# Reworked start of the block kernel: input loads on two DMA queues, broadcast norm gain, hand-ordered V/forget projection of the first two row tiles, later loads of the small constants

A Trainium2 kernel in Tile, reviewed for correctness before it was run.

## The reference

~~~python
import math
import jax, jax.numpy as jnp
from jax import lax
import numpy as np
D_MODEL = 1024
BATCH = 1
SEQ = 1024
DEPTH = 1
CHUNK = 64
N_ATTN_HEADS = 8
HEAD_DIM = 64
ATTN_WIDTH = N_ATTN_HEADS * HEAD_DIM
CONV_GROUPS = 8
CONV_WIDTH_CH = 512
CONV_K = 3
Q_BLOCK = 128
FFN_HIDDEN = int(math.ceil(8 * D_MODEL / 3 / 256) * 256)
RMS_EPS = 1e-6
_COLS = [ATTN_WIDTH, ATTN_WIDTH, ATTN_WIDTH, N_ATTN_HEADS,
         CONV_WIDTH_CH, CONV_WIDTH_CH, CONV_WIDTH_CH,
         D_MODEL, D_MODEL]
IN_COLS = sum(_COLS)
_SPLITS = list(np.cumsum(_COLS)[:-1])
kernel_name = "hybrid_shortconv_fox_sandwich_block"
def rmsnorm(x, g):
    xf = x.astype(jnp.float32)
    y = xf * lax.rsqrt(jnp.mean(xf * xf, axis=-1, keepdims=True) + RMS_EPS)
    return (y * g.astype(jnp.float32)).astype(x.dtype)
def causal_depthwise_conv(z, w):
    c = z.shape[-1]
    return lax.conv_general_dilated(
        z, w[:, None, :].astype(z.dtype), window_strides=(1,),
        padding=[(CONV_K - 1, 0)], dimension_numbers=("NWC", "WIO", "NWC"),
        feature_group_count=c)
def forgetting_attention(q, k, v, logf):
    s_len = q.shape[1]
    scale = 1.0 / math.sqrt(q.shape[-1])
    c = jnp.cumsum(logf, axis=1).transpose(0, 2, 1)
    outs = []
    for s0 in range(0, s_len, Q_BLOCK):
        s1 = s0 + Q_BLOCK
        logits = jnp.einsum("bqhd,bkhd->bhqk", q[:, s0:s1], k[:, :s1],
                            preferred_element_type=jnp.float32) * scale
        logits = logits + c[:, :, s0:s1, None] - c[:, :, None, :s1]
        qpos = jnp.arange(s0, s1)[:, None]
        kpos = jnp.arange(s1)[None, :]
        logits = jnp.where(kpos <= qpos, logits, -jnp.inf)
        p = jax.nn.softmax(logits, axis=-1)
        outs.append(jnp.einsum("bhqk,bkhd->bqhd", p.astype(v.dtype), v[:, :s1]))
    return jnp.concatenate(outs, axis=1)
def mixer(h, w_in, b_f, conv_w, w_branch, w_out):
    bsz, s_len, _ = h.shape
    proj = jnp.einsum("bsd,dn->bsn", h, w_in)
    q, k, v, f_logit, g_b, g_c, hc, gate_conv, gate_attn = jnp.split(proj, _SPLITS, axis=-1)
    ya = g_b * causal_depthwise_conv(g_c * hc, conv_w)
    shp = (bsz, s_len, N_ATTN_HEADS, HEAD_DIM)
    logf = jax.nn.log_sigmoid(f_logit.astype(jnp.float32) + b_f.astype(jnp.float32))
    yb = forgetting_attention(q.reshape(shp), k.reshape(shp), v.reshape(shp), logf)
    yb = yb.reshape(bsz, s_len, ATTN_WIDTH)
    ya_d = jnp.einsum("bsc,cd->bsd", ya, w_branch[0])
    yb_d = jnp.einsum("bsc,cd->bsd", yb, w_branch[1])
    merged = jax.nn.sigmoid(gate_conv) * ya_d + jax.nn.sigmoid(gate_attn) * yb_d
    return jnp.einsum("bsd,de->bse", merged, w_out)
def swiglu(h, w_gate_up, w_down):
    gu = jnp.einsum("bsd,df->bsf", h, w_gate_up)
    g, u = jnp.split(gu, 2, axis=-1)
    return jnp.einsum("bsf,fd->bsd", jax.nn.silu(g) * u, w_down)
def setup_inputs(seed: int = 0) -> dict:
    key = jax.random.key(seed)
    ks = jax.random.split(key, 12)
    f32 = jnp.float32
    def nrm(k, shape, fan_in):
        return jax.random.normal(k, shape, f32) * (fan_in ** -0.5)
    def gain(k):
        return 1.0 + 0.05 * jax.random.normal(k, (DEPTH, D_MODEL), f32)
    return {
        "x": jax.random.normal(ks[0], (BATCH, SEQ, D_MODEL), f32),
        "norm_mix_pre": gain(ks[1]),
        "norm_mix_post": gain(ks[2]),
        "w_in": nrm(ks[3], (DEPTH, D_MODEL, IN_COLS), D_MODEL),
        "b_f": 2.0 + 0.5 * jax.random.normal(ks[4], (DEPTH, N_ATTN_HEADS), f32),
        "conv_w": nrm(ks[5], (DEPTH, CONV_K, CONV_WIDTH_CH), CONV_K),
        "w_branch": nrm(ks[6], (DEPTH, 2, ATTN_WIDTH, D_MODEL), ATTN_WIDTH),
        "w_out": nrm(ks[7], (DEPTH, D_MODEL, D_MODEL), D_MODEL),
        "norm_ffn_pre": gain(ks[8]),
        "norm_ffn_post": gain(ks[9]),
        "w_gate_up": nrm(ks[10], (DEPTH, D_MODEL, 2 * FFN_HIDDEN), D_MODEL),
        "w_down": nrm(ks[11], (DEPTH, FFN_HIDDEN, D_MODEL), FFN_HIDDEN),
    }
def reference(x, norm_mix_pre, norm_mix_post, w_in, b_f, conv_w, w_branch, w_out,
              norm_ffn_pre, norm_ffn_post, w_gate_up, w_down):
    for l in range(DEPTH):
        h = rmsnorm(x, norm_mix_pre[l])
        m = mixer(h, w_in[l], b_f[l], conv_w[l], w_branch[l], w_out[l])
        x = x + rmsnorm(m, norm_mix_post[l])
        h = rmsnorm(x, norm_ffn_pre[l])
        f = swiglu(h, w_gate_up[l], w_down[l])
        x = x + rmsnorm(f, norm_ffn_post[l])
    return x
_drawn_inputs = setup_inputs
def setup_inputs(seed=0):
    import zlib
    import numpy as np
    out = dict(_drawn_inputs(seed))
    spreads = {}
    factors = {}
    for name, (base, spread) in spreads.items():
        noise = np.random.default_rng([zlib.crc32(name.encode()), seed]).standard_normal(out[name].shape)
        drawn = base * np.exp(spread * noise) if base else spread * noise
        out[name] = __import__('jax').numpy.asarray(drawn.astype(out[name].dtype))
    for name, factor in factors.items():
        out[name] = (out[name] * factor).astype(out[name].dtype)
    return out
~~~

## The kernel before

This version passed the check below.

Parts that the change does not touch are left out, as marked.

~~~python
from collections import defaultdict, deque
from contextlib import ExitStack
from types import SimpleNamespace
import concourse.bass as bass
import concourse.tile as tile
from concourse import mybir
from concourse.masks import make_identity, make_upper_triangular
from concourse._compat import with_exitstack
F32 = mybir.dt.float32
F32R = mybir.dt.float32r
AF = mybir.ActivationFunctionType
ALU = mybir.AluOpType
PSUM = bass.MemoryType.PSUM
DRAM = bass.MemoryType.DRAM
P = 128
S = 1024
D = 1024
KT = D // P
ST = S // P
NC = 512
H = 8
HD = 64
AW = 512
FH = 2816
NF = FH // P
NK = NF // 2
NG = (NK + 1) // 2
EPS = 1e-6
BIG = 1e30
C_Q, C_K, C_V = 0, 512, 1024
C_GB, C_GC, C_HC = 1544, 2056, 2568
C_GATE_C, C_GATE_A = 3080, 4104
VF = AW + H
HV = VF // 2
TAIL = 4
NPRE = 11
B11, B21, B22, T1, T2, T3, T4 = range(7)
@with_exitstack
def block_kernel(
    ctx: ExitStack,
    tc: tile.TileContext,
    x: bass.AP,
    norm_mix_pre: bass.AP,
    norm_mix_post: bass.AP,
    w_in: bass.AP,
    b_f: bass.AP,
    conv_w: bass.AP,
    w_branch: bass.AP,
    w_out: bass.AP,
# ... lines 50 to 54 left out
):
    n1, n2 = slice(0, NC), slice(NC, S)
    engines = ("tensor", "vector", "scalar", "gpsimd", "sync")
    strict = [()]
    class InOrder:
        def __init__(self, name):
            self.name, self.engine = name, getattr(bass_nc, name)
        def __getattr__(self, name):
            def call(*args, **kw):
                ins = getattr(self.engine, name)(*args, **kw)
                if self.name in strict[0] and ins is not None:
                    tc.keep_in_program_order(ins)
                return ins
# ... lines 68 to 73 left out
    o2d = out[0]
    win = w_in[0]
    wout_d = w_out[0]
    wgu = w_gate_up[0]
    wdn = w_down[0]
    def pool(name, bufs=1, side="left", space=None):
        kw = dict(name=name, bufs=bufs)
        if space is not DRAM:
            kw["reuse_waits"] = "tile"
        if space is not None:
            kw["space"] = space
        else:
            kw["side"] = side
        stack = ExitStack()
        ctx.callback(stack.close)
        return stack.enter_context(tc.tile_pool(**kw)), stack.close
    def f32(ap):
        return ap.bitcast(F32)
    def add(o, a, b):
        nc.vector.tensor_tensor(o, a, b, op=ALU.add)
    def sub(o, a, b):
        nc.vector.tensor_tensor(o, a, b, op=ALU.subtract)
    def mul(o, a, b):
        nc.vector.tensor_tensor(o, a, b, op=ALU.mult)
    def pinned(call, *names):
        was, strict[0] = strict[0], names
        call()
        strict[0] = was
    def copy(o, a):
        nc.scalar.activation(o, a, AF.Copy)
    def split(hi, lo, src):
        copy(hi, src)
        sub(lo, src, f32(hi))
    def mm3(ps, a, b, start, stop, **kw):
        ah, al = a
        bh, bl = b
        nc.tensor.matmul(ps, ah, bh, start=start, stop=False, **kw)
        nc.tensor.matmul(ps, ah, bl, start=False, stop=False, **kw)
        nc.tensor.matmul(ps, al, bh, start=False, stop=stop, **kw)
    cpool, _ = pool("const")
    stat, _ = pool("stat", 4, side="right")
    stat.tile([P, 56], F32, name="pad", bufs=1)
    dpool, _ = pool("dram", space=DRAM)
    c_dram = dpool.tile([H, S], F32, name="c_dram")
    v_dram = dpool.tile([S, AW], F32, name="v_dram")
    x2_dram = dpool.tile([S, D], F32, name="x2_dram")
    qk_dram = [dpool.tile([2, P, S], F32, name=f"qk_dram{j}") for j in range(4)]
    ya_dram = [dpool.tile([P, S], F32, name=f"ya_dram{m}") for m in range(4)]
    a_dram = {
        o: [dpool.tile([2, P, NC], F32, name=f"a_dram{o}{g}") for g in range(NG)]
        for o in ("A11", "A12", "A22", "S1", "S2", "S3", "S4")
    }
    pre_dram = [dpool.tile([2, P, NC], F32, name=f"pre_dram{f}") for f in range(NPRE)]
    ri_dram = [dpool.tile([2, S], F32, name=f"ri_dram{j}") for j in range(4)]
    wo_dram = dpool.tile([4, 4, P, 2, NC], F32, name="wo_dram")
    sg_dram = [dpool.tile([2, P, S], F32, name=f"sg_dram{d}") for d in range(8)]
    cw = cpool.tile([P, 4, 4], F32, name="cw")[:, :3, :]
    bf = cpool.tile([P, 2 * H], F32, name="bf")[:, :H]
    ff = cpool.tile([P, ST, H], F32, name="ff")
    ident = cpool.tile([P, P], F32, name="ident")
    make_identity(bass_nc, ident)
    tri = cpool.tile([P, P], F32, name="tri")
    make_upper_triangular(bass_nc, tri)
    ones = cpool.tile([P, P], F32, name="ones")
    nc.vector.memset(ones, 1.0)
    mask = cpool.tile([P, P], F32, name="mask")
    nc.gpsimd.dma_start(bf, b_f[0].partition_broadcast(P))
    def bcast_row(row, p, **kw):
        g = p.tile([P, row.shape[-1]], F32, **kw)
        nc.sync.dma_start(g, row.partition_broadcast(P))
        return g
    def st_tile(name, w=1):
        return stat.tile([P, w], F32, tag=name, name=name)
    def rms_scale(ssq, rest=None, tile_=st_tile, w=1):
        va, sq, r0 = (tile_(n, w) for n in ("va", "sq", "r0"))
        eps = EPS if rest is None else rest
        nc.vector.tensor_scalar(va, ssq, 1.0 / D, eps, op0=ALU.mult, op1=ALU.add)
        if rest is None:
            nc.scalar.activation(sq, va, AF.Sqrt)
        else:
            nc.scalar.activation(sq, ssq, AF.Sqrt, scale=1.0 / D, bias=rest)
        nc.vector.reciprocal(r0, sq)
        t0, r1 = (tile_(n, w) for n in ("t0", "r1"))
        if w == 1:
            nc.vector.scalar_tensor_tensor(t0, r0, va, r0, op0=ALU.mult, op1=ALU.mult)
        else:
            mul(t0, r0, va)
            mul(t0, t0, r0)
        nc.vector.tensor_scalar(t0, t0, -0.5, 1.5, op0=ALU.mult, op1=ALU.add)
        mul(r1, r0, t0)
        return r1
    zp, z_close = pool("z", side="right")
    def z_tile(name, dt=F32, w=S):
        return zp.tile([P, S], dt, tag="z", name=name, bufs=2)[:, :w]
    h_pool, h_close = pool("h1", side="right")
    def h_pair(name, shape):
        return [h_pool.tile(shape, F32R, name=f"{name}{t}") for t in "hl"]
    hB11 = h_pair("hB11", [P, 4, NC])
    hT12 = h_pair("hT12", [P, 2, 4, NC])
    hB21 = h_pair("hB21", [P, 4, NC])
    hT34 = h_pair("hT34", [P, 2, 4, NC])
    hB22 = h_pair("hB22", [P, 4, NC])
    ax, ax_close = pool("ax", side="right")
    ap, ap_close = pool("a")
    ap.tile([P, 32], F32, name="pad")
    av, av_close = pool("av")
    ah, ah_close = pool("ah")
    psa, psa_close = pool("psa", 4, space=PSUM)
    def load_x(st):
        xt = ax.tile([P, D], F32, tag="x", name="xt", bufs=3)
        nc.sync.dma_start(xt, x2d[st * P : (st + 1) * P, :])
        return xt
    wrs = []
    def vf_tile(tag="vf", dt=F32):
        return ap.tile([P, VF + 8], dt, tag=tag, name=tag, bufs=6)[:, :VF]
    def load_wv():
        k = len(wrs)
        wr = ax.tile([P, VF], F32, tag="wr", name="wr", bufs=4) if k < 4 else vf_tile()
        nc.sync.dma_start(wr, win[k * P : (k + 1) * P, C_V : C_V + VF])
        wrs.append(wr)
    strict[0] = engines
    xq = deque([load_x(0)])
    grow = ap.tile([P, D], F32, tag="hn", name="grow", bufs=2)[0:1, :]
    nc.sync.dma_start(grow, norm_mix_pre)
    for _ in range(4):
        load_wv()
    xq.append(load_x(1))
    for _ in range(4):
        load_wv()
    xq.append(load_x(2))
    warm = st_tile("warm")
    nc.scalar.activation(warm, ones[:, 0:1], AF.Sqrt)
    wvh, wvl = (
        av.tile([P, KT, 2, HV + 12], F32R, name=n)[:, :, :, :HV] for n in ("wvh", "wvl")
    )
    gm = ax.tile([P, D], F32, name="gm")
    spin = psa.tile([P, 4, P], F32, tag="mm", name="spin")
    gmp = psa.tile([P, 2, NC], F32, tag="pv", name="gmp", bufs=2)
    def turns(n):
        for _ in range(n):
            nc.tensor.transpose(spin[:, 0, :], ident, ident)
    turns(10)
    for n in range(2):
        nc.tensor.matmul(
            gmp[:, n, :], ones[0:1, :], grow[:, n * NC : (n + 1) * NC], start=True, stop=True
        )
    turns(14)
    def split_wv(k, halves="hl"):
        wr = wrs[k].rearrange("p (n c) -> p n c", n=2)
        if "h" in halves:
            copy(wvh[:, k], wr)
        if "l" in halves:
            sub(wvl[:, k], wr, f32(wvh[:, k]))
    def norm_sum(st):
        xt = xq.popleft()
        hn = ap.tile([P, D], F32, tag="hn", name="hn", bufs=2)
        ssq = st_tile("ssq")
        nc.scalar.activation(hn, xt, AF.Square, accum_out=ssq)
        return xt, hn, ssq
    def norm_rest(st, xt, hn, rs):
        for n in range(2) if st == 0 else (None,):
            c = slice(0, D) if n is None else (n1, n2)[n]
            nc.vector.scalar_tensor_tensor(
                hn[:, c], xt[:, c], rs, gm[:, c] if n is None else gmp[:, n, :],
                op0=ALU.mult, op1=ALU.mult,
            )
        if st + 3 < ST:
            xq.append(load_x(st + 3))
        return hn
    def norm(st):
        xt, hn, ssq = norm_sum(st)
        return norm_rest(st, xt, hn, rms_scale(ssq))
    hraw = None
    def turn(st, hn):
        nonlocal hraw
        sl = st % 4
        ss = slice(sl * P, (sl + 1) * P)
        tps = []
        for q in range(2):
            tp = psa.tile([P, 4, P], F32, tag="mm", name="tp")
            for k in range(4):
                kt = 4 * q + k
                nc.tensor.transpose(tp[:, k, :], hn[:, kt * P : (kt + 1) * P], ident)
            tps.append(tp)
        if st < 4:
            if hraw is None:
                hraw = ah.tile([P, KT, NC], F32, name="hraw")
            ops = []
            for q, hb_ in enumerate((hB11, hB21)):
                hh, hl = (t[:, :, ss] for t in hb_)
                if st == 0:
                    copy(hh, tps[q])
                    split_wv(q + 2, "h")
                    sub(hl, tps[q], f32(hh))
                    split_wv(q + 2, "l")
                else:
                    split(hh, hl, tps[q])
                ops.append((hh, hl))
            def rest():
                for q in range(2):
                    copy(hraw[:, 4 * q : 4 * q + 4, ss], tps[q])
            return ops, rest
        b12, b12h, b12l = (
            vf_tile(dt=dt)[:, :NC].rearrange("p (a b) -> p a b", b=P) for dt in (F32, F32R, F32R)
        )
        split(b12h, b12l, tps[0])
        bot = [t[:, :, ss] for t in hB22]
        split(*bot, tps[1])
        copy(b12, tps[0])
        def rest():
            t12, t34 = (
                z_tile(n).rearrange("p (t k s) -> p t k s", t=2, k=4) for n in ("t12", "t34")
            )
            sub(t12[:, 0], b12, hraw[:, 0:4, ss])
            sub(t12[:, 1], tps[1], t12[:, 0])
            sub(t34[:, 0], tps[1], b12)
            sub(t34[:, 1], hraw[:, 4:8, ss], t12[:, 1])
            split(*(t[:, :, :, ss] for t in hT12), t12)
            split(*(t[:, :, :, ss] for t in hT34), t34)
        return [(b12h, b12l), bot], rest
    def w0_tiles():
        return [
            w0.tile([P, KT, P], dt, tag=n, name=n, bufs=1)
            for n, dt in (("r0", F32), ("h0", F32R), ("l0", F32R))
        ]
    def v_tile(st, ops):
        pv = psa.tile([P, 2, NC], F32, tag="pv", name="pv", bufs=2)
        for k in range(KT):
            src = ops[k // 4]
            for n in range(2):
                mm3(
                    pv[:, n, :HV],
                    (src[0][:, k % 4, :], src[1][:, k % 4, :]),
                    (wvh[:, k, n, :], wvl[:, k, n, :]),
                    k == 0,
                    k == KT - 1,
                )
        vs = av.tile([P, VF + 8], F32, tag="vs", name="vs", bufs=2)[:, :VF]
        copy(vs.rearrange("p (n c) -> p n c", n=2), pv[:, :, :HV])
        nc.gpsimd.dma_start(v_dram[st * P : (st + 1) * P, :], vs[:, :AW])
        add(ff[:, st, :], vs[:, AW:VF], bf)
    xt0, hn0, ssq0 = norm_sum(0)
    rs0 = rms_scale(ssq0)
    for k in range(2):
        split_wv(k, "h")
    norm_rest(0, xt0, hn0, rs0)
    for k in range(2):
        split_wv(k, "l")
    cur = turn(0, hn0)
    split_wv(4)
    one = norm_sum(1)
    split_wv(5)
    for n in range(2):
        copy(gm[:, n * NC : (n + 1) * NC], gmp[:, n, :])
    rs1 = rms_scale(one[2])
    split_wv(6)
    hn = norm_rest(1, *one[:2], rs1)
    split_wv(7)
    sub(mask, tri, ident)
    nc.vector.tensor_scalar(mask, mask, BIG, None, op0=ALU.mult)
    strict[0] = ("vector", "scalar")
    for st in range(ST):
        ops, rest = cur
        if st + 1 < ST:
            cur = turn(st + 1, hn)
        if st + 2 < ST:
            hn = norm(st + 2)
        if st + 3 == ST:
            ax_close()
            w0, w0_close = pool("w0", side="right")
            r0, h0, l0 = w0_tiles()
            nc.sync.dma_start(r0, win[:, C_Q : C_Q + P].rearrange("(k p) m -> p k m", p=P))
            split(h0, l0, r0)
        v_tile(st, ops)
        rest()
        strict[0] = ()
    ah_close()
# ... lines 351 to 358 left out
    def wtile(tag, bufs, dt=F32, shape=(P, KT, P)):
        return wpool.tile(list(shape), dt, tag=tag, name=tag, bufs=bufs)
# ... lines 361 to 374 left out
    LO, UP = slice(0, 4), slice(4, 8)
    def prep_first(src1, there=None):
        if there is None:
            r1 = raw_t()
            nc.sync.dma_start(r1, kmaj(src1))
            h1, l1 = hi_t(), lo_t()
            split(h1, l1, r1)
        else:
            r1, h1, l1 = there
        return dict(A11=(h1[:, LO], l1[:, LO]), A12=(h1[:, UP], l1[:, UP])), r1
    def prep_rest(src2, r1, behind=False):
        r2 = raw_t()
        nc.sync.dma_start(r2, kmaj(src2))
        a11, a12, a21, a22 = r1[:, LO], r1[:, UP], r2[:, LO], r2[:, UP]
        sx = wtile("sx", 1)
        s2, s3 = sx[:, LO], sx[:, UP]
        (pinned if behind else lambda call, _: call())(lambda: sub(s3, a11, a21), "vector")
        s1 = a21
        add(s1, a21, a22)
        sub(s2, s1, a11)
        hx, lx = hi_t(), lo_t()
        split(hx, lx, sx)
        h2, l2 = hi_t(), lo_t()
        split(h2, l2, r2)
        s4 = s4_t()
        sub(s4, a12, s2)
        h4, l4 = s4h_t(), s4l_t()
        split(h4, l4, s4)
        return dict(
            S2=(hx[:, LO], lx[:, LO]), S3=(hx[:, UP], lx[:, UP]),
            S1=(h2[:, LO], l2[:, LO]), A22=(h2[:, UP], l2[:, UP]),
# ... lines 406 to 410 left out
    def prep_rest_alone(src1, src2):
        r1 = raw_t()
        nc.sync.dma_start(r1, kmaj(src1))
        return prep_rest(src2, r1, True)
    def bank(psp, name):
        return psp.tile([P, NC], F32, tag="mm", name=name)
    def prod(ps, w, b, first):
        (ah, al), (bh, bl) = w, b
        kw = {} if first else dict(skip_group_check=True)
        for k in range(4):
            mm3(
                ps,
                (ah[:, k, :], al[:, k, :]),
                (bh[:, k, :], bl[:, k, :]),
                first and k == 0,
                k == 3,
                **kw,
            )
    def t_(tmp, name):
        return tmp.tile([P, NC], F32, tag=name, name=name)
    def strassen_firsts(ws, hb, psp, tmp):
        b1s = [bank(psp, "b1") for _ in ws]
        p1s = [t_(tmp, "c21") for _ in ws]
        for w, b1, p1 in zip(ws, b1s, p1s):
            prod(b1, w["A11"], hb[B11], True)
            copy(p1, b1)
        for w, b1 in zip(ws, b1s):
            prod(b1, w["A12"], hb[B21], False)
        return list(zip(b1s, p1s))
    def strassen(w, hb, psp, tmp, p1=None, mid=None):
        b1 = None
        if p1 is None:
            b1 = bank(psp, "b1")
            prod(b1, w["A11"], hb[B11], True)
            p1 = t_(tmp, "c21")
            copy(p1, b1)
        b2, b3 = bank(psp, "b2"), bank(psp, "b3")
        prod(b2, w["S2"], hb[T2], True)
        c12 = t_(tmp, "c12")
        add(c12, p1, b2)
        prod(b3, w["S1"], hb[T1], True)
        c22 = t_(tmp, "c22")
        add(c22, p1, b3)
        if b1 is not None:
            prod(b1, w["A12"], hb[B21], False)
        prod(b2, w["S3"], hb[T3], False)
        add(c22, c22, b2)
        if mid is not None:
            mid()
        prod(b3, w["S4"], hb[B22], False)
        add(c12, c12, b3)
        prod(b2, w["A22"], hb[T4], False)
        c21 = p1
        add(c21, p1, b2)
        return b1, c12, c21, c22
    class Pairs:
# ... lines 467 to 470 left out
        def more(self):
            if self.srcs and len(self.q) < 2:
                self.q.append(self.prep(*self.srcs.popleft()))
        def get(self, more=True):
            while more and len(self.q) < 2 and self.srcs:
                self.more()
            return self.q.popleft()
# ... lines 478 to 481 left out
    def wcols(c0):
        return win[:, c0 : c0 + P]
    jobs = [("qk", j, C_Q + j * P, C_K + j * P) for j in range(4)]
    for m in (0, 2):
        for i in (m, m + 1):
            jobs.append(("z", i, C_GC + i * P, C_HC + i * P))
        jobs.append(("gb", m, C_GB + m * P, C_GB + (m + 1) * P))
    jobs += [("gate", d, C_GATE_C + d * P, C_GATE_A + d * P) for d in range(8)]
    pairs = Pairs([(wcols(a), wcols(b)) for _, _, a, b in jobs[2:]])
    nc.sync.dma_start(cw, conv_w[0].rearrange("t (c p) -> p t c", p=P))
    def forget_sums():
        tmp = s4_t().rearrange("p a b -> p (a b)").rearrange("p (n s h) -> n p s h", n=8, s=ST)
        names = ["na", "ea", "u1", "ln", "d1", "ru", "logf", "pre"]
        def ft(name):
            return tmp[names.index(name)]
        na = ft("na")
        nc.vector.scalar_tensor_tensor(na, ff, -1.0, ff, op0=ALU.mult, op1=ALU.min)
        ea = ft("ea")
        nc.scalar.activation(ea, na, AF.Exp)
# ... lines 501 to 505 left out
        nc.vector.tensor_scalar(d1, u1, -1.0, None, op0=ALU.add)
        sub(d1, ea, d1)
        ru = ft("ru")
        nc.vector.reciprocal(ru, u1)
        mul(d1, d1, ru)
        add(ln, ln, d1)
        logf = ft("logf")
        nc.vector.scalar_tensor_tensor(logf, ff, 0.0, ln, op0=ALU.min, op1=ALU.subtract)
        pre = ft("pre")
        nc.gpsimd.memset(pre[:, 0, :], 0.0)
        for st in range(1, ST):
            add(pre[:, st, :], pre[:, st - 1, :], logf[:, st - 1, :])
        return logf, pre
    def forget_store(logf, pre):
        cps = bank(psm, "cps")[:, : ST * H].rearrange("p (s h) -> p s h", s=ST)
        nc.tensor.matmul(cps, tri, logf, start=True, stop=False)
        nc.tensor.matmul(cps, ones, pre, start=False, stop=True)
        cs_ = t0_.tile([P, H, ST], F32, name="cs_")
        nc.vector.tensor_copy(cs_, cps.rearrange("p s h -> p h s"))
        ctp = bank(psm, "ctp")[:, :P]
        nc.tensor.transpose(ctp[: H * ST, :], cs_.rearrange("p h s -> p (h s)"), ident)
        cT = t0_.tile([H * ST, P], F32, name="cT")
        nc.vector.tensor_copy(cT, ctp[: H * ST, :])
        nc.gpsimd.dma_start(c_dram.rearrange("h (s p) -> (h s) p", p=P), cT)
    def cb_of(j, e, again=False):
        key = j, e, again
        if key not in cbs:
            p = t1 if j % 2 and not again else t0_
            cbs[key] = bcast_row(c_dram[2 * j + e], p, tag="cb", name="cb", bufs=2)
        return cbs[key]
# ... lines 536 to 545 left out
    def split_q(j, c):
        qq, (qh, ql, _, _) = qks[j][0], stacks[j]
        nc.scalar.activation(qh[:, c], qq[:, c], AF.Copy, scale=-0.125)
        return lambda: nc.vector.scalar_tensor_tensor(
            ql[:, c], qq[:, c], -0.125, f32(qh[:, c]), op0=ALU.mult, op1=ALU.subtract
        )
    def split_k(j, c):
        _, _, kh, kl = stacks[j]
        copy(kh[:, c], f32(kl[:, c]))
        if c.stop == S:
            return lambda: sub(kl, f32(kl), f32(kh))
    def load_v(j):
        if j:
            t = t1.tile([P, ST, P], F32, tag="v", name="v", bufs=2)
        else:
            t = z_tile("v0").rearrange("p (s c) -> p s c", c=P)
        nc.sync.dma_start(
            t, v_dram[:, j * P : (j + 1) * P].rearrange("(s p) c -> p s c", p=P)
        )
        vs_[j] = t
    def qk(j, i):
# ... lines 567 to 569 left out
        sps = [pss.tile([P, 2, NC], F32, tag="S", name="sp", bufs=2) for _ in range(1 + wide)]
        parts = [(0, n // 2), (n // 2, n)] if wide else [(0, n)]
        qi = slice(i * P, (i + 1) * P)
        for b, (k0, k1) in enumerate(parts):
            for x, (q_, k_) in enumerate(((qh, kh), (qh, kl), (ql, kh))):
                for e in range(2):
                    r = slice(e * HD, (e + 1) * HD)
                    out_ = sps[e][:, b] if wide else sps[0][:, e]
                    nc.tensor.matmul(
                        out_[:, : k1 - k0], q_[r, qi], k_[r, k0:k1],
                        start=(x == 0), stop=(x == 2),
# ... lines 581 to 587 left out
    def row_of(j, i, e):
        return cb_of(j, e, j == 3 and i > 3)
    def mask_of(t, i):
        j = steps[t][0]
        for e in range(2):
            c = row_of(j, i, e)[:, i * P : (i + 1) * P]
            nc.gpsimd.tensor_tensor(c, c, mask, op=ALU.add)
    def p_tile(t, e):
        if (t, e) not in ps_:
            if t == 1:
                ps_[t, e] = flat(wtile("sx", 1) if e else raw_t())
            else:
                ps_[t, e] = (t1 if t % 2 else t0_).tile([P, S], F32, tag="p", name="pt", bufs=2)
# ... lines 601 to 629 left out
    def turn_bank(t, e, half, engine):
# ... lines 631 to 634 left out
        if (t, e) not in ptTs:
            ptTs[t, e] = (
                t1.tile([P, ST, P], F32, tag="pT", name="ptT", bufs=4)
# ... lines 638 to 640 left out
        tps = pss.tile([P, 4, P], F32, tag="T", name="tps", bufs=2)
        for k in ks:
            nc.tensor.transpose(
                tps[:, k - ks[0], :], ps_[t, e][:, k * P : (k + 1) * P], ident
            )
        o, a = ptTs[t, e][:, ks[0] : ks[-1] + 1, :], tps[:, : len(ks), :]
        def drain():
            if engine == "ACT":
                copy(o, a)
            else:
                nc.vector.tensor_copy(o, a)
# ... lines 652 to 654 left out
    NU = len(steps)
    sps, nms, ps_, ptTs = {}, {}, {}, {}
    def step_qk(t):
        j, rows_ = steps[t]
        if j not in rsums:
            rsums[j] = t0_.tile([P, 4 * ST], F32, tag="rsum", name="rsum", bufs=2)[:, : 2 * ST]
        for i in rows_:
            sps[t, i] = qk(j, i)
    def last_pair(w):
        ma, mb = (pst.tile([P, NC], F32, tag=t, name=t) for t in ("ma", "mb"))
        def pr(ps, a, b, first):
            prod(ps, w[a], h1b[b], first)
        c21, c12, c22, c11 = (t_(pp, n) for n in ("c21", "c12", "c22", "so"))
        all_ = slice(0, S)
        mask_of(0, 7)
        nc.scalar.activation(warm, ones[:, 0:1], AF.Exp)
        pr(ma, "A11", B11, True)
        copy(c21, ma)
        pr(mb, "A12", B21, True)
        qk_tiles(0)
        lows = split_q(0, all_), split_k(0, all_)
        add(c11, c21, mb)
        for low in lows:
            low()
        load_v(0)
        pr(ma, "S2", T2, True)
        add(c12, c21, ma)
        pr(mb, "S1", T1, True)
        add(c22, c21, mb)
        step_qk(0)
# ... lines 685 to 688 left out
        mask_of(1, 6)
        pr(ma, "S3", T3, False)
        add(c22, c22, ma)
        pr(mb, "S4", B22, False)
        add(c12, c12, mb)
        step_qk(1)
        drains = [turn_bank(0, 0, half, eng) for half, eng in ((0, "ACT"), (1, "DVE"))]
        for d in drains:
            d()
        row_max(1, 6, 0)
        expo(1, 6, 0)
        row_max(1, 6, 1)
        pr(ma, "A22", T4, False)
        add(c21, c21, ma)
        drains = [turn_bank(0, 1, half, eng) for half, eng in ((0, "ACT"), (1, "DVE"))]
        for d in drains:
            d()
# ... lines 706 to 708 left out
    def wo_load(n):
        k, c = divmod(n, 4)
        r, h, l = w0_tiles()
        for slot, (row, half) in enumerate(((k, 1), (k, 0), (4 + k, 0), (4 + k, 1))):
            c0 = half * NC + c * P
            pinned(
                lambda: nc.sync.dma_start(
                    r[:, slot], wout_d[row * P : (row + 1) * P, c0 : c0 + P]
                ),
                "sync",
            )
        def cut():
            for o, a, b in ((4, 0, 1), (5, 3, 4), (6, 3, 0), (7, 2, 5)):
                sub(r[:, o], r[:, a], r[:, b])
            split(h[:, 4:], l[:, 4:], r[:, 4:])
        def store():
            for hl, t in enumerate((h, l)):
                nc.scalar.dma_start(
                    wo_dram[:, k, :, hl, c * P : (c + 1) * P].rearrange("o p m -> p o m"),
                    f32(t[:, 4:]),
                )
        return cut, store
    side = {}
    def do(f, *args):
        return lambda: f(*args)
    zts = {}
    h1b = [hB11, hB21, hB22]
    for hh, hl in (hT12, hT34):
        h1b += [(hh[:, b], hl[:, b]) for b in range(2)]
    for ij, (kind, j, _, _) in enumerate(jobs):
        mid = None
        if ij in side:
            cut, store = side.pop(ij)
            mid = do(pinned, cut, "vector", "scalar")
        if ij == 2:
            logf_pre = forget_sums()
        if ij == 4:
            forget_store(*logf_pre)
        if ij < 2:
            if ij == 0:
                r1 = raw_t()
                nc.sync.dma_start(r1, kmaj(wcols(jobs[1][2])))
                t0_.tile([P, S], F32, tag="p", name="room", bufs=2)
                h1, l1 = (
                    kblk(t0_.tile([P, S], F32R, tag="cb", name=n, bufs=2)) for n in ("h1", "l1")
                )
                split(h1, l1, r1)
                heads = [prep_first(None, t) for t in ((r0, h0, l0), (r1, h1, l1))]
                for _ in range(2):
                    bank(psm, "spare")
                strict[0] = ("tensor", "scalar")
                firsts = strassen_firsts([w for w, _ in heads], h1b, psm, pp)
                strict[0] = ()
            (w, r1), (c11, p1) = heads[ij], firsts[ij]
            w = {**w, **prep_rest(wcols(jobs[ij][3]), r1)}
            if ij == 1:
                pairs.q.append(pairs.prep(*pairs.srcs.popleft()))
            _, c12, c21, c22 = strassen(w, h1b, psm, pp, p1, mid)
        elif ij < len(jobs) - 1:
            if ij == 12:
                k_load(0)
                q_load(0)
# ... lines 771 to 779 left out
        if kind == "qk":
            so = pp.tile([P, NC], F32, tag="so", name="so")
            copy(so, c11)
            for r, c, t in ((0, n1, so), (0, n2, c12), (1, n1, c21), (1, n2, c22)):
                nc.gpsimd.dma_start(qk_dram[j][r, :, c], t)
        elif kind == "z":
            zt = z_tile("zt")
# ... lines 787 to 789 left out
        elif kind == "gb":
            for m, parts in ((j, (c11, c12)), (j + 1, (c21, c22))):
                zt = zts.pop(m)
                for n in range(2):
                    o = n * NC
                    ot = pp.tile([P, NC], F32, tag="so", name="ot")
                    nc.vector.tensor_scalar(
                        ot, zt[:, o : o + NC], cw[:, 2, m : m + 1], None, op0=ALU.mult
                    )
                    for t in (1, 0):
                        back = 2 - t
                        skip = 0 if n else back
                        nc.vector.scalar_tensor_tensor(
                            ot[:, skip:], zt[:, o + skip - back : o + NC - back],
                            cw[:, t, m : m + 1], ot[:, skip:],
                            op0=ALU.mult, op1=ALU.add,
                        )
                    mul(ot, ot, parts[n])
                    nc.gpsimd.dma_start(ya_dram[m][:, o : o + NC], ot)
        else:
            so = c11
            strict[0] = ()
            if ij < len(jobs) - 1:
                so = pp.tile([P, NC], F32, tag="so", name="so")
# ... lines 814 to 816 left out
            for r, c, t in ((0, n1, so), (0, n2, c12), (1, n1, c21), (1, n2, c22)):
                nc.gpsimd.dma_start(sg_dram[j][r, :, c], t)
        if mid is not None:
            pinned(store, "scalar")
        if ij < len(jobs) - 2:
            side[ij + 1] = wo_load(ij)
    pp_close()
    w0_close()
    h_close()
    um_pool, um_close = pool("um", side="right")
    um = um_pool.tile([P, KT, S], F32, name="um")
    yb_pool, yb_close = pool("yb", side="right")
    yb = yb_pool.tile([P, 4, S], F32, name="yb")
    tp_, tp_close = pool("att3")
    def halves_of(n):
        return [
            tp_.tile([P, 4, NC], F32R, tag=f"y{t}{n}", name=f"y{t}{n}", bufs=1) for t in "hl"
        ]
    ya2 = [halves_of(n) for n in range(2)]
    def sg_tile():
        return tp_.tile([P, NC], F32, tag="sg", name="sg", bufs=4)
# ... lines 838 to 867 left out
    def branch_a(d, n, psp, tag):
        ns = (n1, n2)[n]
        ps = psp.tile([P, NC], F32, tag=tag, name="pba")
# ... lines 871 to 877 left out
    FILL = [(d, n) for n in range(2) for d in range(2)]
# ... lines 879 to 886 left out
    def inverse_rows(j, psp, tag, bufs=1):
        tr = psp.tile([P, 4, P], F32, tag=tag, name="tr", bufs=bufs)[: 2 * ST, 0, :]
        nc.tensor.transpose(tr, invs[j], ident)
        def drain():
            rT = t1.tile([2 * ST, P], F32, tag="rT", name="rT", bufs=2)
# ... lines 892 to 896 left out
            rb = rbs[j] = tp_.tile([P, S], F32, tag="rb", name="rb", bufs=1)
# ... lines 898 to 903 left out
    def pv_pair(t):
        j, rows_ = steps[t]
        k0 = 0
        for i in rows_:
            if i % 4 == 3:
                po[0] = pst.tile([P, 4, P], F32, tag="ma", name="po")
# ... lines 910 to 1055 left out
    def x_tile(n, p=None):
        return (p or wx).tile([P, 2, 4, NC], F32R, tag=f"x{n}", name=f"x{n}", bufs=1)
# ... lines 1058 to 1060 left out
    def load_wo(o, k):
        nc.sync.dma_start(f32(wo[o][:, :, k, :]), wo_dram[o - T1, k])
    def cut_wo(w, ops):
        for h, (o, row, cols) in enumerate(ops):
            wr = w[:, (n1, n2)[h]]
# ... lines 1066 to 1070 left out
    PAIRS = ST // 2
# ... lines 1072 to 1095 left out
    for n in range(2):
        ns = slice(n * NC, (n + 1) * NC)
        for d in range(KT):
# ... lines 1099 to 1107 left out
            ps = psm.tile([P, NC], F32, tag="mm", name="pbb")
# ... lines 1109 to 1135 left out
    def st2(name, bufs=2):
        return ep.tile([P, 2], F32, tag=name, name=name, bufs=bufs)
    def scale2(ssq):
        return rms_scale(ssq, None, lambda n, w: st2(n), 2)
    def square(src, acc):
        junk = ep.tile([P, NC], F32, tag="junk", name="junk")
        nc.scalar.activation(junk, src, AF.Square, accum_out=acc)
    sx = wtile("sx", 1)
    for i in range(1, PAIRS):
        first_ops(i, hi_t(), lo_t())
        sums(i, ep.tile([P, 4, P], F32, name="s3") if i == 3 else sx[:, 4 * i - 4 : 4 * i])
    def load_xt(st):
        xt = ep.tile([P, D], F32, name="xt") if st % 3 == 2 else z_tile("xt")
# ... lines 1149 to 1155 left out
    def first(i):
        b1s[i] = pk.tile([P, NC], F32, tag="p1", name="p1")
        prod(b1s[i], firsts[i]["A11"], wob[B11], True)
        t = raw_t() if i < 3 else ep.tile([P, KT, P], F32, name="keep")
# ... lines 1160 to 1200 left out
    def e_norm(i):
# ... lines 1202 to 1204 left out
        tt = keeps[i], ep.tile([P, D], F32, tag="t", name="tt", bufs=1)
# ... lines 1206 to 1226 left out
    def e_turn(i):
        for e in range(2):
            st = 2 * i + e
            ss = slice(st * P, (st + 1) * P)
            for q in range(2):
                tp = psm.tile([P, 4, P], F32, tag="mm", name="tp")
                def turns():
                    for k in range(4):
                        kt = 4 * q + k
# ... lines 1236 to 1247 left out
    for k in (0, 2):
        w = ep.tile([P, D], F32, tag="t", name="wr", bufs=1)
# ... lines 1250 to 1252 left out
    FIRSTS = [*range(2, NPRE), 0, 1]
# ... lines 1254 to 1313 left out
    def begin_early(f):
        if f == 2:
            raw_t()
        f_begin(f, pk.tile([P, NC], F32, tag="p1", name="b1"), early[f])
# ... lines 1318 to 1336 left out
    hch = hc_pool.tile([P, 4, NC], F32R, name="hch")
    hcl = hc_pool.tile([P, 4, NC], F32R, name="hcl")
# ... lines 1339 to 1409 left out
    gfo = gp.tile([P, D], F32, name="gfo")
    tl = [gp.tile([P, 2, NC], F32, name=f"tl{g}") for g in range(NG)]
    gp.tile([P, D], F32, tag="x2", name="room", bufs=4)
    gp.tile([P, 2, NC], F32, tag="graw", name="room", bufs=4)
    tk = [gp.tile([P, 2, NC], F32, name=f"tk{g}") for g in range(NG)]
    count = {"raw": 0, "ops": 1}
    SETS = TAIL
    def cut(t, g):
        return t[:, : min(2, NK - 2 * g)]
    def g_tile(tag, bufs, dt=F32):
        return gp.tile([P, 2, NC], dt, tag=tag, name=tag, bufs=bufs)
# ... lines 1421 to 1488 left out
    def banks():
        return [bank(psm, "pd") for _ in range(4)]
    def down(acc, ops, k, sl, start, stop, first):
        (ah, al), (bh, bl) = ops
        ss = slice(sl * P, (sl + 1) * P)
# ... lines 1494 to 1519 left out
    def wide(name, w=4):
        return gp.tile([P, w], F32, name=name)
    sums = {n: wide(f"sum_{n}") for n in ("c11", "c12", "c22", "c21", "both", "rest")}
    wide("pad", 80)
    def sq_scale(o, c, key, sl):
        junk = gp.tile([P, NC], F32, tag="junk", name="junk", bufs=2)
        nc.scalar.activation(junk, c, AF.Square, accum_out=sums[key][:, sl : sl + 1])
        mul(o, c, gfo[:, n1 if key in ("c11", "c21") else n2])
    def load_x2(tile_):
        xt = gp.tile([P, D], F32, tag="x2", name="x2t", bufs=4)
        nc.sync.dma_start(xt, x2_dram[tile_ * P : (tile_ + 1) * P, :])
        return xt
    def finish(tile_, xt, rs, parts):
        for ns, c in parts:
            nc.vector.scalar_tensor_tensor(c, c, rs, xt[:, ns], op0=ALU.mult, op1=ALU.add)
# ... lines 1535 to 1578 left out
_INS = [
# ... lines 1580 to 1582 left out
_OUTS = [((1, S, D), "float32")]
def kernel(**inputs):
# ... lines 1585 to 1593 left out
    for name in _INS:
        a = _np.ascontiguousarray(inputs[name])
        arrays[f"in_{name}_dram"] = a
        args.append(
            nc.dram_tensor(
# ... lines 1599 to 1601 left out
    for i, (shape, dtype) in enumerate(_OUTS):
        dt = _mybir.dt.from_np(_np.dtype(dtype))
        args.append(nc.dram_tensor(f"out_{i}_dram", shape, dt, kind="ExternalOutput").ap())
# ... lines 1605 to 1609 left out
~~~

## The change

The change shortens the start-up before the tensor engine has useful work. The V weights and the norm gain now load over both the sync and scalar DMA queues, and the gain comes in as a broadcast DMA in place of a matmul through PSUM. The projections of row tiles 0 and 1 are written out as separate hi·hi, lo·hi and hi·lo passes, so each matmul can run as soon as its own split operand is ready. The `bf` and `cw` loads and the mask arithmetic move off the critical start.

~~~diff
--- before.py
+++ after.py
@@ -136,23 +136,27 @@
     make_upper_triangular(bass_nc, tri)
     ones = cpool.tile([P, P], F32, name="ones")
     nc.vector.memset(ones, 1.0)
     mask = cpool.tile([P, P], F32, name="mask")
-    nc.gpsimd.dma_start(bf, b_f[0].partition_broadcast(P))
     def bcast_row(row, p, **kw):
         g = p.tile([P, row.shape[-1]], F32, **kw)
         nc.sync.dma_start(g, row.partition_broadcast(P))
         return g
     def st_tile(name, w=1):
         return stat.tile([P, w], F32, tag=name, name=name)
     def rms_scale(ssq, rest=None, tile_=st_tile, w=1):
-        va, sq, r0 = (tile_(n, w) for n in ("va", "sq", "r0"))
+        return rms_finish(*rms_root(ssq, rest, tile_, w), tile_, w)
+    def rms_root(ssq, rest=None, tile_=st_tile, w=1):
+        va, sq = (tile_(n, w) for n in ("va", "sq"))
         eps = EPS if rest is None else rest
         nc.vector.tensor_scalar(va, ssq, 1.0 / D, eps, op0=ALU.mult, op1=ALU.add)
         if rest is None:
             nc.scalar.activation(sq, va, AF.Sqrt)
         else:
             nc.scalar.activation(sq, ssq, AF.Sqrt, scale=1.0 / D, bias=rest)
+        return va, sq
+    def rms_finish(va, sq, tile_=st_tile, w=1):
+        r0 = tile_("r0", w)
         nc.vector.reciprocal(r0, sq)
         t0, r1 = (tile_(n, w) for n in ("t0", "r1"))
         if w == 1:
             nc.vector.scalar_tensor_tensor(t0, r0, va, r0, op0=ALU.mult, op1=ALU.mult)
@@ -185,40 +189,31 @@
         return xt
     wrs = []
     def vf_tile(tag="vf", dt=F32):
         return ap.tile([P, VF + 8], dt, tag=tag, name=tag, bufs=6)[:, :VF]
-    def load_wv():
+    def load_wv(engine):
         k = len(wrs)
         wr = ax.tile([P, VF], F32, tag="wr", name="wr", bufs=4) if k < 4 else vf_tile()
-        nc.sync.dma_start(wr, win[k * P : (k + 1) * P, C_V : C_V + VF])
+        engine.dma_start(wr, win[k * P : (k + 1) * P, C_V : C_V + VF])
         wrs.append(wr)
     strict[0] = engines
+    gm = ax.tile([P, D], F32, name="gm")
     xq = deque([load_x(0)])
-    grow = ap.tile([P, D], F32, tag="hn", name="grow", bufs=2)[0:1, :]
-    nc.sync.dma_start(grow, norm_mix_pre)
-    for _ in range(4):
-        load_wv()
+    nc.scalar.dma_start(gm, norm_mix_pre[0].partition_broadcast(P))
+    for k in range(3):
+        load_wv((nc.sync, nc.scalar)[k % 2])
     xq.append(load_x(1))
-    for _ in range(4):
-        load_wv()
+    for k in range(3, KT):
+        load_wv((nc.sync, nc.scalar)[k % 2])
     xq.append(load_x(2))
     warm = st_tile("warm")
     nc.scalar.activation(warm, ones[:, 0:1], AF.Sqrt)
     wvh, wvl = (
         av.tile([P, KT, 2, HV + 12], F32R, name=n)[:, :, :, :HV] for n in ("wvh", "wvl")
     )
-    gm = ax.tile([P, D], F32, name="gm")
     spin = psa.tile([P, 4, P], F32, tag="mm", name="spin")
-    gmp = psa.tile([P, 2, NC], F32, tag="pv", name="gmp", bufs=2)
-    def turns(n):
-        for _ in range(n):
-            nc.tensor.transpose(spin[:, 0, :], ident, ident)
-    turns(10)
-    for n in range(2):
-        nc.tensor.matmul(
-            gmp[:, n, :], ones[0:1, :], grow[:, n * NC : (n + 1) * NC], start=True, stop=True
-        )
-    turns(14)
+    for _ in range(26):
+        nc.tensor.transpose(spin[:, 0, :], ident, ident)
     def split_wv(k, halves="hl"):
         wr = wrs[k].rearrange("p (n c) -> p n c", n=2)
         if "h" in halves:
             copy(wvh[:, k], wr)
@@ -230,49 +225,40 @@
         ssq = st_tile("ssq")
         nc.scalar.activation(hn, xt, AF.Square, accum_out=ssq)
         return xt, hn, ssq
     def norm_rest(st, xt, hn, rs):
-        for n in range(2) if st == 0 else (None,):
-            c = slice(0, D) if n is None else (n1, n2)[n]
+        for c in (n1, n2) if st < 2 else (slice(0, D),):
             nc.vector.scalar_tensor_tensor(
-                hn[:, c], xt[:, c], rs, gm[:, c] if n is None else gmp[:, n, :],
-                op0=ALU.mult, op1=ALU.mult,
+                hn[:, c], xt[:, c], rs, gm[:, c], op0=ALU.mult, op1=ALU.mult
             )
         if st + 3 < ST:
             xq.append(load_x(st + 3))
         return hn
     def norm(st):
         xt, hn, ssq = norm_sum(st)
         return norm_rest(st, xt, hn, rms_scale(ssq))
-    hraw = None
+    hraw = ah.tile([P, KT, NC], F32, name="hraw")
+    def turned(hn, q):
+        tp = psa.tile([P, 4, P], F32, tag="mm", name="tp")
+        for k in range(4):
+            kt = 4 * q + k
+            nc.tensor.transpose(tp[:, k, :], hn[:, kt * P : (kt + 1) * P], ident)
+        return tp
+    def upper(st, tps):
+        ss = slice(st * P, (st + 1) * P)
+        ops = [tuple(t[:, :, ss] for t in b) for b in (hB11, hB21)]
+        def rest():
+            for q in range(2):
+                copy(hraw[:, 4 * q : 4 * q + 4, ss], tps[q])
+        return ops, rest
     def turn(st, hn):
-        nonlocal hraw
         sl = st % 4
         ss = slice(sl * P, (sl + 1) * P)
-        tps = []
-        for q in range(2):
-            tp = psa.tile([P, 4, P], F32, tag="mm", name="tp")
-            for k in range(4):
-                kt = 4 * q + k
-                nc.tensor.transpose(tp[:, k, :], hn[:, kt * P : (kt + 1) * P], ident)
-            tps.append(tp)
+        tps = [turned(hn, q) for q in range(2)]
         if st < 4:
-            if hraw is None:
-                hraw = ah.tile([P, KT, NC], F32, name="hraw")
-            ops = []
-            for q, hb_ in enumerate((hB11, hB21)):
-                hh, hl = (t[:, :, ss] for t in hb_)
-                if st == 0:
-                    copy(hh, tps[q])
-                    split_wv(q + 2, "h")
-                    sub(hl, tps[q], f32(hh))
-                    split_wv(q + 2, "l")
-                else:
-                    split(hh, hl, tps[q])
-                ops.append((hh, hl))
-            def rest():
-                for q in range(2):
-                    copy(hraw[:, 4 * q : 4 * q + 4, ss], tps[q])
+            ops, rest = upper(st, tps)
+            for op, tp in zip(ops, tps):
+                split(*op, tp)
             return ops, rest
         b12, b12h, b12l = (
             vf_tile(dt=dt)[:, :NC].rearrange("p (a b) -> p a b", b=P) for dt in (F32, F32R, F32R)
         )
@@ -295,10 +281,25 @@
         return [
             w0.tile([P, KT, P], dt, tag=n, name=n, bufs=1)
             for n, dt in (("r0", F32), ("h0", F32R), ("l0", F32R))
         ]
+    PASSES = dict(hh=(0, wvh), lh=(1, wvh), hl=(0, wvl))
+    def v_bank():
+        return psa.tile([P, 2, NC], F32, tag="pv", name="pv", bufs=2)
+    def v_mm(pv, ops, k, which, start=False, stop=False):
+        half, w = PASSES[which]
+        for n in range(2):
+            nc.tensor.matmul(
+                pv[:, n, :HV], ops[k // 4][half][:, k % 4, :], w[:, k, n, :],
+                start=start, stop=stop,
+            )
+    def v_out(st, pv):
+        vs = av.tile([P, VF + 8], F32, tag="vs", name="vs", bufs=2)[:, :VF]
+        copy(vs.rearrange("p (n c) -> p n c", n=2), pv[:, :, :HV])
+        nc.gpsimd.dma_start(v_dram[st * P : (st + 1) * P, :], vs[:, :AW])
+        return lambda: add(ff[:, st, :], vs[:, AW:VF], bf)
     def v_tile(st, ops):
-        pv = psa.tile([P, 2, NC], F32, tag="pv", name="pv", bufs=2)
+        pv = v_bank()
         for k in range(KT):
             src = ops[k // 4]
             for n in range(2):
                 mm3(
@@ -307,38 +308,96 @@
                     (wvh[:, k, n, :], wvl[:, k, n, :]),
                     k == 0,
                     k == KT - 1,
                 )
-        vs = av.tile([P, VF + 8], F32, tag="vs", name="vs", bufs=2)[:, :VF]
-        copy(vs.rearrange("p (n c) -> p n c", n=2), pv[:, :, :HV])
-        nc.gpsimd.dma_start(v_dram[st * P : (st + 1) * P, :], vs[:, :AW])
-        add(ff[:, st, :], vs[:, AW:VF], bf)
-    xt0, hn0, ssq0 = norm_sum(0)
-    rs0 = rms_scale(ssq0)
-    for k in range(2):
+        v_out(st, pv)()
+    def high(op, tp):
+        copy(op[0], tp)
+    def low(op, tp):
+        sub(op[1], tp, f32(op[0]))
+    one = norm_sum(0)
+    rs0 = rms_scale(one[2])
+    for k in range(3):
         split_wv(k, "h")
-    norm_rest(0, xt0, hn0, rs0)
-    for k in range(2):
+    hn0 = norm_rest(0, *one[:2], rs0)
+    split_wv(0, "l")
+    tp0 = [turned(hn0, q) for q in range(2)]
+    op0, rest0 = upper(0, tp0)
+    high(op0[0], tp0[0])
+    low(op0[0], tp0[0])
+    high(op0[1], tp0[1])
+    split_wv(1, "l")
+    split_wv(2, "l")
+    one = norm_sum(1)
+    root = rms_root(one[2])
+    low(op0[1], tp0[1])
+    split_wv(3, "h")
+    for k in range(4, KT):
+        split_wv(k, "h")
+    rs1 = rms_finish(*root)
+    hn1 = norm_rest(1, *one[:2], rs1)
+    pv0 = v_bank()
+    def v0(k, which, **kw):
+        v_mm(pv0, op0, k, which, **kw)
+    for k in range(3):
+        v0(k, "hh", start=k == 0)
+    v0(0, "hl")
+    for k in range(3):
+        v0(k, "lh")
+    v0(1, "hl")
+    for k in (3, 4, 5, 6):
+        v0(k, "hh")
+        v0(k, "lh")
+        if k == 3:
+            v0(2, "hl")
+    tp1 = [turned(hn1, q) for q in range(2)]
+    for which in ("hh", "lh"):
+        v0(7, which)
+    op1, rest1 = upper(1, tp1)
+    for k in (3, 4):
         split_wv(k, "l")
-    cur = turn(0, hn0)
-    split_wv(4)
-    one = norm_sum(1)
-    split_wv(5)
-    for n in range(2):
-        copy(gm[:, n * NC : (n + 1) * NC], gmp[:, n, :])
-    rs1 = rms_scale(one[2])
-    split_wv(6)
-    hn = norm_rest(1, *one[:2], rs1)
-    split_wv(7)
-    sub(mask, tri, ident)
-    nc.vector.tensor_scalar(mask, mask, BIG, None, op0=ALU.mult)
+        v0(k, "hl")
+    high(op1[0], tp1[0])
+    low(op1[0], tp1[0])
+    high(op1[1], tp1[1])
+    split_wv(5, "l")
+    low(op1[1], tp1[1])
+    for k in (6, 7):
+        split_wv(k, "l")
+    pv1 = v_bank()
+    def v1(k, which, **kw):
+        v_mm(pv1, op1, k, which, **kw)
+    for which in ("hh", "lh", "hl"):
+        for k in range(4):
+            v1(k, which, start=which == "hh" and k == 0)
+    v0(5, "hl")
+    for which in ("hh", "lh"):
+        for k in range(4, KT):
+            v1(k, which)
+    rest0()
+    hn = norm(2)
+    cur = turn(2, hn)
+    for k in (6, 7):
+        v0(k, "hl", stop=k == 7)
+    ff0 = v_out(0, pv0)
+    rest1()
+    for k in range(4, KT):
+        v1(k, "hl", stop=k == 7)
+    hn = norm(3)
+    ff1 = v_out(1, pv1)
+    nc.gpsimd.dma_start(bf, b_f[0].partition_broadcast(P))
     strict[0] = ("vector", "scalar")
-    for st in range(ST):
+    for st in range(2, ST):
         ops, rest = cur
         if st + 1 < ST:
             cur = turn(st + 1, hn)
         if st + 2 < ST:
             hn = norm(st + 2)
+        if st == 2:
+            ff0()
+            ff1()
+            sub(mask, tri, ident)
+            nc.vector.tensor_scalar(mask, mask, BIG, None, op0=ALU.mult)
         if st + 3 == ST:
             ax_close()
             w0, w0_close = pool("w0", side="right")
             r0, h0, l0 = w0_tiles()
@@ -487,9 +546,8 @@
             jobs.append(("z", i, C_GC + i * P, C_HC + i * P))
         jobs.append(("gb", m, C_GB + m * P, C_GB + (m + 1) * P))
     jobs += [("gate", d, C_GATE_C + d * P, C_GATE_A + d * P) for d in range(8)]
     pairs = Pairs([(wcols(a), wcols(b)) for _, _, a, b in jobs[2:]])
-    nc.sync.dma_start(cw, conv_w[0].rearrange("t (c p) -> p t c", p=P))
     def forget_sums():
         tmp = s4_t().rearrange("p a b -> p (a b)").rearrange("p (n s h) -> n p s h", n=8, s=ST)
         names = ["na", "ea", "u1", "ln", "d1", "ru", "logf", "pre"]
         def ft(name):
@@ -739,8 +797,13 @@
         mid = None
         if ij in side:
             cut, store = side.pop(ij)
             mid = do(pinned, cut, "vector", "scalar")
+        if ij == 1:
+            pinned(
+                lambda: nc.sync.dma_start(cw, conv_w[0].rearrange("t (c p) -> p t c", p=P)),
+                "sync",
+            )
         if ij == 2:
             logf_pre = forget_sums()
         if ij == 4:
             forget_store(*logf_pre)
~~~

## The check

The check is the build for the chip, then a run in the instruction-level simulator with its race detector on. The run must end, and the outputs must be finite and agree with the reference within bounds. The ways it can end:

A. it passes
B. a data race: two accesses to the same memory (SBUF, PSUM or DRAM) that nothing orders, a PSUM bank conflict among them
C. a semaphore race: a wait that different increments can meet, or an increment or clear that is not ordered with a wait and can change what the wait sees
D. deadlock or hang: instructions wait on each other for ever, whether the build finds the cycle, the simulator stops, or the run times out
E. NaN or inf turns up in an output or on the way
F. wrong values: finite, but they differ from the reference by more than the check allows
G. a read of memory that was never written or still holds another tile's data, or an access out of bounds
H. the build refuses the kernel: no space, an operand or instruction that the hardware rules do not allow, or a check of the builder such as low-precision accumulation
I. the chip stops the program with an error

## The review, before the run

**PSUM accumulation in `pv0` and `pv1` (highest risk).** The single `mm3` loop becomes three hand-scheduled passes.
- For `pv0`, `hh` covers k=0–2, then 3–6, then 7. `lh` covers the same sets. `hl` covers 0, 1, 2 (inside `if k == 3`), 3 and 4, 5, then 6 and 7. Each pass covers all eight k exactly once.
- For `pv1`, all three passes cover 0–3, then `hh`/`lh` cover 4–7, then `hl` covers 4–7.
- `start` is set only on the first `hh` at k=0 and `stop` only on the final `hl` at k=7, for each n.
- Each `pv[:, n]` is 512 fp32, one bank. The interleaved groups (two n of `pv0`, two of `pv1`) therefore sit in four separate banks, and no start flag clears another group's written-bits. This is the PSUM page's zero-region rule.
- `PASSES` picks the same three products as `mm3`.

**Operands before use.**
- `wvh` 0–2 are split before the first `v0`; 3 and 4–7 are split before `for k in (3, 4, 5, 6)`.
- `wvl` 0, 1 and 2 precede their `hl` calls. 3 and 4 are split in the same loop body, and 5–7 before `pv1` starts.
- `high`/`low` of both halves of `op0` and `op1` precede every pass that reads them.

**Slots under full program order.** With `strict[0] = engines`, a slot wait hangs if, for every slot of the tag, the old tile's last reader comes later in the code and stands in its engine's order behind the waiting write or an instruction that depends on it.
- Tag `mm` has 4 slots: spin, tp0a, tp0b and tp1a fill them, and tp1b takes spin's. `turn(2, hn)` needs the tp0 slots, and `rest0()` stands before it. `turn(3)` needs the tp1 slots, and `rest1()` stands before the loop.
- Tag `pv` has 2 slots: `v_tile(2)` needs `pv0`, which `v_out(0, pv0)` has read.
- Tag `hn` has 2 slots: `norm(2)` needs hn0, transposed in `tp0`. `norm(3)` needs hn1, transposed in `tp1`. `norm(4)` needs hn2, transposed in `turn(2)`.
- Tag `x` has 3 slots: each `load_x(st + 3)` follows the last read of `x[st]`.
- Tag `vs` has 2 slots: the deferred `ff0()` and `ff1()` run at `st == 2`, before `v_tile(2)` asks for a third tile.
- Tag `wr` has 4 slots for k=0–3. Tag `vf` has 6 slots, four of them used by weights and free again before `turn(4)`.

Every dependency points backwards in code order, so pinning closes no cycle.

**Moved loads.** The `bf` DMA is written before `ff0()`/`ff1()`, its first readers. The `cw` DMA at `ij == 1` precedes its first reader, the `gb` job at ij=6. It is pinned on sync behind `wo_load(0)`, whose wait for `r0` is met by subtractions of job 0; nothing on that path needs `cw`. `mask` is computed at `st == 2`, long before `mask_of`.

**`gm`.** The broadcast DMA on the scalar queue is a plain HWDGE copy, the form `bcast_row` uses from sync. Both queues already carried DMAs. `norm_rest` reads `gm` from SBUF after a tracked dependency.

**PSUM collisions.** ScalarE (`high`, `rest`) and VectorE (`low`) read the same `tp` bank. `low` needs `high`'s output. `low` against the later `rest` relies on Tile's same-bank serialisation, as `split` followed by `rest` did before.

**Helpers.** `rms_scale` passes `(va, sq, tile_, w)` through in the right order, so `scale2` with w=2 keeps its path. `upper` uses `st * P`, equal to the old slice for st<4. `hraw` no longer needs `nonlocal`. The `low` in `last_pair` is local there.

**Space.** No tag or size is added. `grow` shared `hn`, and `gmp` shared `pv`. Only the order of tags inside `ax` and `ap` shifts, and later pools still wait for earlier tiles.

**Numerics.** The same 24 products are summed per output in a different order in fp32. The gain is now copied, not multiplied by ones.

The least trusted place is the pinned stretch from `tp1` to `ff1`, where one late reader of a PSUM slot could stop the build. The counts above close it.

A 89%, B 2%, C 1%, D 3%, E 0.5%, F 1.5%, G 1%, H 1.5%, I 0.5%.

Forecast: A.

## The result

The version passed the check. It also gave the right result on a Trainium2 chip.

## An earlier try

An earlier version of this change was refused by the build:

~~~text
ValueError: DMA of tensor cw_141 needs 1536 descriptors, 97 per DMA engine including its semaphore entry when spread over all 16 engines; the Pool's descriptor ring holds 62 data descriptors plus one semaphore entry per engine, so at most 992 data descriptors in all. One descriptor moves the last dimension of the access pattern, a run of 1 element(s) of 4 bytes, and the other dimensions repeat it 1536 times in total (access pattern [[16, 128], [1, 12], [1, 1]]). Split this dma_start into several smaller ones (along the last dimension for a long row, along the first for many rows).
  line 1668, in kernel: with _tile.TileContext(nc) as tc:
~~~

From that version to this one:

~~~diff
--- before.py
+++ after.py
@@ -794,20 +794,20 @@
     for hh, hl in (hT12, hT34):
         h1b += [(hh[:, b], hl[:, b]) for b in range(2)]
     for ij, (kind, j, _, _) in enumerate(jobs):
         mid = None
         if ij in side:
             cut, store = side.pop(ij)
             mid = do(pinned, cut, "vector", "scalar")
         if ij == 1:
             pinned(
-                lambda: nc.gpsimd.dma_start(cw, conv_w[0].rearrange("t (c p) -> p t c", p=P)),
-                "gpsimd",
+                lambda: nc.sync.dma_start(cw, conv_w[0].rearrange("t (c p) -> p t c", p=P)),
+                "sync",
             )
         if ij == 2:
             logf_pre = forget_sums()
         if ij == 4:
             forget_store(*logf_pre)
         if ij < 2:
             if ij == 0:
                 r1 = raw_t()
                 nc.sync.dma_start(r1, kmaj(wcols(jobs[1][2])))
~~~

## Why

**The three passes sum the same 24 products.** For `pv0`, the `hh` and `lh` calls each cover k = 0–2, 3–6 and 7. The `hl` calls cover 0, 1, 2, then 3 and 4, then 5, then 6 and 7. Each pass takes every k once. `start` is true only for `hh` at k = 0, once per half n, and `stop` only for `hl` at k = 7.

Each `pv[:, n]` spans 512 fp32, one 2 KiB bank, so the four open groups of `pv0` and `pv1` use four banks. The Trainium skill's PSUM page says a start clears the written-bits of the whole bank in the quadrants it writes. A second `start` inside one group, say `start=k == 0` on `hl` too, would make that matmul overwrite the partial sum (not run).

**Operands are written before they are used, in code order.** `wvh` 0–2 precede the first `v0`, and 3–7 precede the loop over `(3, 4, 5, 6)`. `wvl` 5–7 precede `pv1 = v_bank()`. With `strict[0] = engines`, every dependency in this stretch points backwards in the code, so program order closes no cycle.

**Slots of tag `mm`.** There are four. `spin`, the two tiles of `tp0` and the first of `tp1` fill them, and the second of `tp1` takes the slot of `spin`. `turn(2, hn)` needs the `tp0` slots, whose last readers are the copies in `rest0()`. That call stands before `hn = norm(2)` and `cur = turn(2, hn)`.

Suppose `rest0()` stood after `turn(2, hn)`. In code order the transposes and their split would come first and the holder's last reads second. The transposes would wait for the slot, the split's copy for the transposes, and `rest0()` would stand behind that copy in ScalarE's order. That is a deadlock at build time (not run). `rest1()` likewise stands before `turn(3)`.

**Tags `hn`, `x`, `pv` and `vs`.** Each old tile's last reader precedes the new tile's first write. The closest case is `vs`, with two slots: `ff0()` and `ff1()` run at `st == 2`, before `v_tile(2)` writes the third tile. If they followed it, the new tile's copy would wait for a slot held until `ff0()`. `ff0()` would stand in VectorE's order behind an add that waits for that copy (not run).

**The small loads.** `nc.gpsimd.dma_start(bf, ...)` precedes `ff0()`, its first reader. `cw` loads at `ij == 1`; its first reader in the printed code is the `gb` job, index 6 after four `qk` and two `z` jobs.

**The queue of `cw` is decided by the earlier try.** From GpSimd the build refused it: "1536 descriptors, 97 per DMA engine including its semaphore entry". The pattern is 128 × 12 runs of one element; 1536 / 16 = 96, plus one. The Pool ring holds 62 data descriptors plus one semaphore entry per engine. On sync the same count is far below the 65,535 per engine that the DMA page of the Trainium skill gives for SP and ACT. Between the two versions only this call's engine and its pin changed.

**What is not settled.** No run leaves out a single ordering line, so each slip above except the queue of `cw` rests on reading. No time is shown, so whether the start became shorter is open. The parts of the kernel left out are covered by the pass alone.

## On a chip

A simulator pass alone leaves open the chip's own timing, such as how the sync and scalar loads interleave on the shared DMA engines described in the skill's DMA page. Here the stated result closes correctness for the chip run made: it gave the right values on a Trainium2 chip. Speed remains open, since nothing shown times either version.

## The review in hindsight

The forecast was right. The deciding step was the count of passes and slots under full program order, ending in "Every dependency points backwards in code order, so pinning closes no cycle." The individual counts for `mm`, `pv`, `hn`, `x` and `vs` hold against the code.

One count was left unsaid, without harm to the verdict. Under "Moved loads" the `cw` DMA was closed by order alone: it "precedes its first reader, the `gb` job at ij=6" and stands behind `wo_load(0)`. Its descriptor count was not worked out, though `conv_w[0].rearrange("t (c p) -> p t c", p=P)` makes every run one element long, 128 × 12 = 1536 in all. The earlier try shows that this number, with the issuing queue, decides whether the build accepts the load. On sync it is harmless, and the kernel before already issued the same load there, so the forecast did not suffer.

## What to carry to other kernels

When a DMA moves to another issuing engine, count its descriptors again: one per contiguous run, divided over the engines it uses, plus the semaphore entry, against that queue's limit. A load that sync takes easily can be refused from GpSimd. When a matmul loop is rewritten as hand-ordered passes, list each pass's indices, and check that each open accumulation group has one start, on its first matmul, in a bank, or in quadrants of a bank, of its own. When engines are pinned to program order, check for every reused slot that the old tile's last reader stands earlier in the code than the new tile's first write.
